# A change to a kernel

A Trainium2 kernel in Tile. Each change is traced through the code before it is run; then its result is given, and at the end why.

## The inputs

From the reference program:

~~~python
D_MODEL = 1024
BATCH = 1
SEQ = 256
DEPTH = 2
DEC_BATCH = 8
DEC_SEQ = 1
PAST_LEN = 256
PAGE_SIZE = 128
HEAD_DIM = D_MODEL // 16
HEADS_PER_GROUP = 4
ATTN_GROUPS = ((128, 1), (512, 4), (2048, 16))
N_GROUPS = len(ATTN_GROUPS)
N_HEADS = N_GROUPS * HEADS_PER_GROUP
ATTN_WIDTH = N_HEADS * HEAD_DIM
POOL_WINDOWS = (2, 4, 8, 16)
POOL_WIDTH = D_MODEL // 4
POOL_GROUP_DIM = POOL_WIDTH // len(POOL_WINDOWS)
POOL_STATE = max(POOL_WINDOWS) - 1
D_FF = ((8 * D_MODEL // 3 + 127) // 128) * 128
N_MOD = 9
IN_WIDTH = 3 * ATTN_WIDTH + POOL_WIDTH + 2 * D_MODEL
EPS = 1e-6
kernel_name = "hybrid_dilated_pool_decoder_step"
_drawn_inputs = setup_inputs
def setup_inputs(seed: int = 0) -> dict:
    key = jax.random.key(seed)
    ks = jax.random.split(key, 32)
    f32 = jnp.float32
    def nrm(k, shape, s):
        return jax.random.normal(k, shape, f32) * s
    def cshape(w):
        return (DEPTH, DEC_BATCH, min(w, PAST_LEN), HEADS_PER_GROUP, HEAD_DIM)
    w0, w1, w2 = ATTN_GROUPS[0][0], ATTN_GROUPS[1][0], ATTN_GROUPS[2][0]
    return {
        'x_prompt': nrm(ks[0], (BATCH, SEQ, D_MODEL), 1.0),
        'x_sample': nrm(ks[1], (DEC_BATCH, DEC_SEQ, D_MODEL), 1.0),
        'cache_k_g0': nrm(ks[2], cshape(w0), 1.0),
        'cache_v_g0': nrm(ks[3], cshape(w0), 1.0),
        'cache_k_g1': nrm(ks[4], cshape(w1), 1.0),
        'cache_v_g1': nrm(ks[5], cshape(w1), 1.0),
        'cache_k_g2': nrm(ks[6], cshape(w2), 1.0),
        'cache_v_g2': nrm(ks[7], cshape(w2), 1.0),
        'state_pool': nrm(ks[8], (DEPTH, DEC_BATCH, POOL_STATE, POOL_WIDTH), 1.0),
        'c_prompt': nrm(ks[9], (BATCH, D_MODEL), 1.0),
        'c_sample': nrm(ks[10], (DEC_BATCH, D_MODEL), 1.0),
        'w_ada': nrm(ks[11], (DEPTH, D_MODEL, N_MOD * D_MODEL), 0.5 * D_MODEL ** -0.5),
        'b_ada': nrm(ks[12], (DEPTH, N_MOD * D_MODEL), 0.02),
        'norm_g': 1.0 + nrm(ks[13], (DEPTH, 3, D_MODEL), 0.02),
        'ffn_w1': nrm(ks[14], (DEPTH, 2, D_MODEL, 2 * D_FF), D_MODEL ** -0.5),
        'ffn_w2': nrm(ks[15], (DEPTH, 2, D_FF, D_MODEL), D_FF ** -0.5),
        'w_in': nrm(ks[16], (DEPTH, D_MODEL, IN_WIDTH), D_MODEL ** -0.5),
        'q_norm_g': 1.0 + nrm(ks[17], (DEPTH, HEAD_DIM), 0.02),
        'k_norm_g': 1.0 + nrm(ks[18], (DEPTH, HEAD_DIM), 0.02),
        'w_oa': nrm(ks[19], (DEPTH, ATTN_WIDTH, D_MODEL), ATTN_WIDTH ** -0.5),
        'pool_w': nrm(ks[20], (DEPTH, len(POOL_WINDOWS), POOL_GROUP_DIM, POOL_GROUP_DIM), POOL_GROUP_DIM ** -0.5),
        'pool_scale': 1.0 + nrm(ks[21], (DEPTH, POOL_WIDTH), 0.02),
        'w_op': nrm(ks[22], (DEPTH, POOL_WIDTH, D_MODEL), POOL_WIDTH ** -0.5),
        'w_out': nrm(ks[23], (DEPTH, D_MODEL, D_MODEL), D_MODEL ** -0.5),
    }
def setup_inputs(seed=0):
    import zlib
    import numpy as np
    out = dict(_drawn_inputs(seed))
    spreads = {}
    factors = {'norm_g': 2.829, 'q_norm_g': 48.531, 'k_norm_g': 8.665, 'pool_scale': 8.0}
    for name, (base, spread) in spreads.items():
        noise = np.random.default_rng([zlib.crc32(name.encode()), seed]).standard_normal(out[name].shape)
        drawn = base * np.exp(spread * noise) if base else spread * noise
        out[name] = __import__('jax').numpy.asarray(drawn.astype(out[name].dtype))
    for name, factor in factors.items():
        out[name] = (out[name] * factor).astype(out[name].dtype)
    return out
~~~

## The kernel

This version passes the check below. Parts that the changes do not touch are left out, as marked.

~~~python
import heapq
from contextlib import ExitStack
import concourse.bass as bass
import concourse.tile as tile
from concourse import mybir
from concourse._compat import with_exitstack
F32 = mybir.dt.float32
F32R = mybir.dt.float32r
I32 = mybir.dt.int32
AF = mybir.ActivationFunctionType
OP = mybir.AluOpType
AX = mybir.AxisListType
PSUM = bass.MemoryType.PSUM
P = 128
D = 1024
KC = 8
FF = 2816
FC = 22
NP = 256
NS = 8
NT = NP + NS
DEPTH = 2
EPS = 1e-6
SEGS = ((0, 32), (32, 16), (48, 4))
PIECES = (([(0, 0, 13)], 0, 13), ([(0, 0, 13)], 13, 13), ([(0, 0, 6), (1, 6, 7)], 26, 13),
          ([(1, 0, 9), (2, 9, 4)], 39, 13))
ADA_RUNS = ((18, 6), (0, 6), (8, 6), (8, 6), (0, 6))
ADA_AT = ((2, 4, 6, 7, 9, 10, 12, 13, 15, 16, 18, 19, 21, 22, 24, 25, 27, 28), (),
          (61, 63, 65, 67, 69, 71, 73, 75), (95, 98, 101, 104, 107, 110, 113, 116), ())
FIRST = ((0, 4), (4, 6), (6, 8))
FIRST_LOADS = (("a", 0), ("w", 0), ("a", 1), ("w", 1), ("w", 2), ("a", 2), ("w", 3))
WARM = ((512, 14), (264, 10), (256, 10), (128, 10), (384, 8), (512, 6))
FIRST_ORDER = (("warm", 8), ("use", 0, 1), ("use", 0, 0), ("warm", 12), ("norm", 0), ("use", 1, 1),
               ("split", 0), ("warm", 3), ("use", 1, 0), ("warm", 1), ("norm", 1), ("mm", 0, 0), ("split", 1),
               ("warm", 3), ("split", 2), ("mm", 1, 0), ("mm", 0, 1), ("use", 2, 1), ("mm", 0, 2),
               ("use", 2, 0), ("mm", 1, 1), ("mm", 1, 2), ("norm", 2), ("mm", 2, 0), ("mm", 2, 2),
               ("mm", 2, 1), ("split", 3))
SLOPES = [2.0 ** (-8.0 * h / 12) for h in range(1, 13)]
C_DIST = 0
C_BO = C_DIST + 3 * 256
C_CNT = C_BO + 36
C_I2 = C_CNT + 2 * 16
C_FM = C_I2 + 64
C_G = C_FM + 2
C_PM = C_G + 16
C_BLK = C_PM + 2
C_NEG = C_BLK + 128
C_SB = C_NEG + 128
C_IW = C_SB + 55
C_LM = C_IW + 2
C_N = C_LM + 1
F_ID = 0
F_C = F_ID + 128
F_N = F_C + KC * 32
R_B = 0
R_G = R_B + DEPTH * 72
R_QG = R_G + DEPTH * 24
R_KG = R_QG + DEPTH
R_PS = R_KG + DEPTH
R_N = R_PS + DEPTH * 2
class Clock:
    LATENCY = 0.35
    def __init__(self):
        self.t, self.n, self.tasks = 0.0, 0, []
        self.free_at = {}
    def free(self, what):
        while self.free_at.get(what, 0.0) > self.t:
            yield min(self.free_at[what] - self.t, 0.3)
    def hold(self, what, eng=None):
        self.free_at[what] = eng.t + self.LATENCY if eng else 1e9
    def spawn(self, gen, delay=0.0):
        self.n += 1
        heapq.heappush(self.tasks, (self.t + delay, self.n, gen))
    def run(self, until):
        while self.tasks and self.tasks[0][0] <= until:
            _, n, gen = heapq.heappop(self.tasks)
            d = next(gen, None)
            if d is not None:
                heapq.heappush(self.tasks, (self.t + d, n, gen))
    def tick(self, dt):
        self.t += dt
        self.run(self.t)
    def drain(self):
        while self.tasks:
            self.t = max(self.t, self.tasks[0][0])
            self.run(self.t)
class Engine:
    def __init__(self, eng, clock, fixed, each):
        self.eng, self.clock, self.fixed, self.each, self.t = eng, clock, fixed, each, 0.0
    def __getattr__(self, name):
        f = getattr(self.eng, name)
        def emit(*a, **k):
            n = 1
            for d in (a[1] if name == "tensor_reduce" else a[0]).shape[1:]:
                n *= d
            self.t = max(self.t, self.clock.t + 0.2) + self.fixed + self.each * n
            return f(*a, **k)
        return emit
    def done(self):
        return max(0.0, self.t - self.clock.t) + Clock.LATENCY
class Weights:
    RAW, HI, LO = 3, 4, 4
    def __init__(self, nc, act, vec, src, extra, raw_pool, hi_pool, lo_pool, on_tile):
        self.nc, self.A, self.V = nc, act, vec
        self.rp, self.hp, self.lp = raw_pool, hi_pool, lo_pool
        self.on_tile, self.bufs = on_tile, self.HI
        self.src, self.slot, self.tiles = [], [], src.shape[0]
        for t in range(src.shape[0]):
            self.src += extra.get(t, [])
            self.slot.append(len(self.src))
            self.src.append(src[t])
        self.n = len(self.src)
        self.raw, self.hi, self.lo = {}, {}, {}
        self.loaded = self.high = self.low = self.seen = 0
    def load_to(self, n):
        while self.loaded < min(n, self.n):
            t = self.rp.tile([P, 16 * 128], F32, name="wraw")
            self.nc.sync.dma_start(t, self.src[self.loaded])
            self.raw[self.loaded] = t
            self.loaded += 1
    def half(self, i):
        return self.raw[self.slot[i // 2]][:, (i % 2) * 1024:(i % 2) * 1024 + 1024]
    def high_to(self, n):
        while self.high < min(n, 2 * self.tiles):
            i = self.high
            self.load_to(self.slot[i // 2] + 1)
            self.hi[i] = self.hp.tile([P, 1024], F32R, name="whi", bufs=self.bufs)
            self.A.copy(self.hi[i], self.half(i))
            self.high += 1
    def low_to(self, n):
        while self.low < min(n, 4 * self.tiles):
            i, c = self.low // 2, self.low % 2 * 512
            self.high_to(i + 1)
            if c == 0:
                self.lo[i] = self.lp.tile([P, 1024], F32R, name="wlo", bufs=self.bufs)
            self.V.tensor_tensor(self.lo[i][:, c:c + 512], self.half(i)[:, c:c + 512],
                                         self.hi[i][:, c:c + 512].bitcast(F32), op=OP.subtract)
            self.low += 1
    def get(self, b, ahead=True):
        t, i = b // 16, b // 8
        if ahead:
            while self.seen <= t:
                self.on_tile(self.seen)
                self.seen += 1
            self.high_to(i + self.HI)
            self.low_to(b // 4 + 2 * self.LO - 2)
            self.load_to(self.slot[t] + self.RAW)
        c = (b % 8) * 128
        return self.hi[i][:, c:c + 128], self.lo[i][:, c:c + 128]
@with_exitstack
def decoder_step_kernel(ctx: ExitStack, tc: tile.TileContext, wts, ada0, ada, xin, first_in, consts_in, sel_in,
                        params_in, poolw_in, ksamp, vsamp, state, cg0, cg1, cg2, cpool,
                        yout, rows_out, og0, og1, og2, opool):
    nc = tc.nc
    pool = lambda name, bufs, **kw: ctx.enter_context(tc.tile_pool(name=name, bufs=bufs, **kw))
    cst = pool("cst", 1)
    modp = pool("modp", 2)
    hp = pool("hp", 1)
    rawp = pool("rawp", Weights.RAW)
    hip = pool("hip", Weights.HI)
    lop = pool("lop", Weights.LO)
    adap = pool("adap", 2)
    sml = pool("sml", 2)
    ps_mm = pool("ps_mm", 3, space=PSUM)
    ps_ada = pool("ps_ada", 1, space=PSUM)
    ps_sc = pool("ps_sc", 2, space=PSUM)
    ps_tr = pool("ps_tr", 1, space=PSUM)
    ps_oo = pool("ps_oo", 1, space=PSUM)
    ctx.enter_context(tc.manual_schedule())
    clock = Clock()
    V = Engine(nc.vector, clock, 0.12, 1.04e-3)
    A = Engine(nc.scalar, clock, 0.15, 0.86e-3)
    G = Engine(nc.gpsimd, clock, 0.15, 2.2e-3)
    fc = cst.tile([P, F_N], F32, name="fc")
    nc.scalar.dma_start(fc, first_in)
    par = cst.tile([P, R_N], F32, name="par")
    nc.scalar.dma_start(par, params_in)
    x = cst.tile([P, KC, NT], F32, name="x")
    cc = cst.tile([P, C_N], F32, name="cc")
    hs = cst.tile([P, 12, P], F32R, name="hs")
    nc.gpsimd.dma_start(hs, sel_in)
    ident = fc[:, F_ID:F_ID + 128]
    ones_d = cst.tile([P, P], F32, name="ones_d")
    G.memset(ones_d, 1.0 / D)
    sc_t = fc[:, F_C:F_C + KC * 32].rearrange("p (k t) -> p k t", t=32)
    A.activation(sc_t, sc_t, AF.Silu)
    qg8 = cst.tile([P, DEPTH], F32, name="qg8")
    cst1 = ones_d[:, 0:1]
    acc = cst.tile([P, 288], F32, name="acc")
    G.memset(acc[:, NT:288], 1.0)
    mods = [modp.tile([P, 9, KC, 9], F32, name="mods") for _ in range(DEPTH)]
    ada_order = [(l, k, q) for l in range(DEPTH) for k in range(9) for q in range(4)][8:]
    in_stream, in_fill = [], []
    for n, (s_, f_) in enumerate(ADA_RUNS):
        in_stream.append([ada_order.pop(0) for _ in range(s_)])
        in_fill += [ada_order.pop(0) for _ in range(f_)]
    ada_raw = []
    ada_acc = {}
    def ada_src(l, k, q):
        return ada[(l * 9 + k) * 4 + q - 8]
    def ada_load(n, pool_, tag, bufs):
        for _ in range(n):
            if in_fill:
                a = in_fill.pop(0)
                t = pool_.tile([P, 2, 4, 256], F32, name="araw", tag=tag, bufs=bufs)
                nc.sync.dma_start(t, ada_src(*a).rearrange("p (k c n) -> p k c n", k=2, c=4))
                ada_raw.append((a, t))
    def ada_acc_tile(q, ps_pool, tag):
        if q == 0:
            ada_acc["pa"] = ps_pool.tile([P, 256], F32, name="pa", tag=tag)
        return ada_acc["pa"]
    def ada_use(n, ps_pool, tag):
        done = []
        for _ in range(min(n, len(ada_raw))):
            (l, k, q), t = ada_raw.pop(0)
            pa = ada_acc_tile(q, ps_pool, tag)
            for r in range(2):
                for c in range(4):
                    nc.tensor.matmul(pa[32 * c:32 * c + 32], sc_t[:, 2 * q + r], t[:, r, c],
                                     start=(q + r == 0), stop=(q == 3 and r == 1), tile_position=(0, 32 * c))
            clock.t += 0.93
            if q == 3:
                done.append((l, k, 0, KC, pa))
        return done
    def ada_extra(s_, a):
        ada_raw.insert(0, (a, W.raw.pop(s_).rearrange("p (k c n) -> p k c n", k=2, c=4)))
        done = ada_use(1, ps_ada, "pa")
        yield 1.5
        for d in done:
            ada_finish(*d)
    def ada_steps(l, k, m0, m1, pa):
        n = m1 - m0
        tt = sml.tile([P, KC, 32], F32, name="tt", bufs=1)
        V.transpose(tt[:, 0:n].rearrange("p m t -> p (m t)"), pa)
        yield
        dst = mods[l][:, k, m0:m1]
        b = par[:, R_B + l * 72 + k * 8 + m0:R_B + l * 72 + k * 8 + m1]
        V.tensor_tensor(dst, tt[:, 0:n, 0:9], b.unsqueeze(2).to_broadcast([P, n, 9]), op=OP.add)
        yield
        if k % 3 == 1:
            g = par[:, R_G + l * 24 + (k // 3) * 8 + m0:R_G + l * 24 + (k // 3) * 8 + m1]
            V.scalar_tensor_tensor(dst, dst, 1.0, g.unsqueeze(2).to_broadcast([P, n, 9]),
                                           op0=OP.add, op1=OP.mult)
        elif k % 3 == 2:
            V.tensor_scalar(dst, dst, 0.5, None, op0=OP.mult)
    def ada_finish(*args):
        for _ in ada_steps(*args):
            pass
    class Filler:
        def __init__(self, pool_):
            self.pool, self.n, self.step, self.done = pool_, 0, 0, []
            now["fill"] = self
        def load(self):
            if self.n < 2:
                ada_load(1, adap, "araw", 2)
            else:
                ada_load(1, self.pool, "ax", 4)
            self.n += 1
        def use(self):
            self.step += 1
            self.done += ada_use(2, ps_sc, "sc") if self.step < 3 else ada_use(2, ps_ada, "pa")
        def finish(self):
            while self.done:
                ada_finish(*self.done.pop(0))
    now = {}
    copies = []
    for kv in range(2):
        copies.append((og0[kv], cg0[kv]))
        for src, dst in ((cg1, og1), (cg2, og2)):
            for i in range(4):
                copies.append((dst[kv, :, 2 * i:2 * i + 2], src[kv, :, 2 * i:2 * i + 2]))
    copies.append((opool, cpool))
    FILL_AT = {8, 11, 14, 17, 20, 23, 36, 40, 52, 54, 55, 56, 79, 81, 83, 85, 87, 89}
    COPY_AT = ({77, 79, 81}, {25, 27, 29} | set(range(60, 92, 2)))
    def on_tile(t):
        l, u = divmod(t, wts.shape[0] // DEPTH)
        for n, a in enumerate(at_tile.get(t, [])):
            clock.spawn(ada_extra(W.slot[t + 1] - len(at_tile[t]) + n, a), 2.5)
        if u in FILL_AT and "fill" in now:
            now["fill"].load()
        if t == 1:
            nc.sync.dma_start(cc, consts_in)
        if u in COPY_AT[l] and copies:
            o, i = copies.pop(0)
            nc.sync.dma_start(o, i)
    at_tile = {}
    for run, ts in zip(in_stream, ADA_AT):
        for n, t in zip(run, ts):
            at_tile.setdefault(t, []).append(n)
    W = Weights(nc, A, V, wts, {t + 1: [ada_src(*n) for n in v] for t, v in at_tile.items()}, rawp, hip, lop, on_tile)
    def rsqrt(v, y, t, a, side=iter(())):
        V.tensor_scalar(t, v.bitcast(I32), 1, None, op0=OP.logical_shift_right)
# ... lines 293 to 297 left out
        V.tensor_tensor(a, a, v, op=OP.mult)
# ... lines 299 to 301 left out
        V.tensor_tensor(a, y, y, op=OP.mult)
        next(side, None)
        V.tensor_tensor(a, a, v, op=OP.mult)
# ... lines 305 to 307 left out
        V.scalar_tensor_tensor(y, a, 5.0, y, op0=OP.add, op1=OP.mult)
    def sumsq(m):
        if m == 0:
            A.activation(acc[:, 0:NT], x[:, 0], AF.Square)
            return
        sq = sml.tile([P, NT], F32, name="sq", bufs=4)
        A.activation(sq, x[:, m], AF.Square)
        yield 0.0 if m == KC - 1 else A.done()
        V.scalar_tensor_tensor(acc[:, 0:NT], acc[:, 0:NT], EPS * D / P if m == KC - 1 else 0.0, sq,
                                       op0=OP.add, op1=OP.add)
    def rms(side=iter(())):
        ps = ps_oo.tile([P, 288], F32, name="oo")
        nc.tensor.matmul(ps, ones_d, acc, start=True, stop=True)
        vt = sml.tile([P, 9, 32], F32, name="vt", bufs=1)
        next(side, None)
        V.transpose(vt.rearrange("p b r -> p (b r)"), ps)
        return vt
    def rms_rows(vt, side=iter(())):
        y = sml.tile([P, 9], F32, name="ny")
        rsqrt(vt[:, :, 0], y, sml.tile([P, 9], I32, name="nt"), sml.tile([P, 9], F32, name="na"), side)
        rb = sml.tile([P, 9, 32], F32, name="rb", bufs=1)
        rb = rb.rearrange("p b r -> p (b r)")
        V.transpose(rb, y.unsqueeze(2).to_broadcast([P, 9, 32]))
        return rb
    def h_samples(l, i, m0, m1):
        md = mods[l]
        n = m1 - m0
        hs = sml.tile([P, KC, NS], F32, name="hs")[:, 0:n]
        sh = md[:, 3 * i, m0:m1, 1:9]
        V.tensor_tensor(hs, x[:, m0:m1, NP:NT], md[:, 3 * i + 1, m0:m1, 1:9], op=OP.mult)
        rb, hi, lo = yield
        h, lw = hi[:, m0:m1, NP:NT], lo[:, m0:m1, NP:NT]
        V.tensor_tensor(hs, hs, rb[:, NP:NT].unsqueeze(1).to_broadcast([P, n, NS]), op=OP.mult)
        yield
        V.tensor_tensor(h, hs, sh, op=OP.add)
        yield
        V.tensor_tensor(hs, hs, sh, op=OP.add)
        V.tensor_tensor(lw, hs, h.bitcast(F32), op=OP.subtract)
    def h_scale(l, i, m, rb, t):
        V.scalar_tensor_tensor(t, x[:, m, 0:NP], mods[l][:, 3 * i + 1, m, 0:1], rb[:, 0:NP],
                                       op0=OP.mult, op1=OP.mult)
    def h_shift(l, i, m, hi, t):
        A.activation(hi[:, m, 0:NP], t, AF.Identity, bias=mods[l][:, 3 * i, m, 0:1])
    def h_low(l, i, m, hi, lo, t):
        V.scalar_tensor_tensor(lo[:, m, 0:NP], t, mods[l][:, 3 * i, m, 0:1],
                                       hi[:, m, 0:NP].bitcast(F32), op0=OP.add, op1=OP.subtract)
    def new_h():
        return hp.tile([P, KC, NT], F32R, name="h_hi"), hp.tile([P, KC, NT], F32R, name="h_lo")
    def norm_mod(l, i, pool_, fill):
        fill.use()
        smp = h_samples(l, i, 0, KC)
        def before():
            if fill.done and fill.done[0][1] == 3 * i + 1:
                yield from ada_steps(*fill.done.pop(0))
            yield
            next(smp)
        side = before()
        vt = rms(side)
        fill.use()
        fill.use()
        rb = rms_rows(vt, side)
        hi, lo = new_h()
        smp.send((rb, hi, lo))
        ts = []
        for m in range(KC):
            ts.append(pool_.tile([P, NP], F32, name="ht", tag="ft", bufs=8))
            h_scale(l, i, m, rb, ts[m])
            h_shift(l, i, m, hi, ts[m])
            if m == 0:
                next(smp)
        next(smp, None)
        for m in range(KC):
            h_low(l, i, m, hi, lo, ts[m])
        fill.finish()
        return hi, lo
    def block(ps, b, ah, first, ahead=True):
        wh, wl = W.get(b, ahead)
        nc.tensor.matmul(ps, wh, ah, start=first, stop=False)
        nc.tensor.matmul(ps, wl, ah, start=False, stop=False)
        return wh
    def mm(ps, b, ops):
        n = len(ops)
        for k, (ah, al) in enumerate(ops):
            wh = block(ps, b + k, ah, k == 0)
            nc.tensor.matmul(ps, wh, al, start=False, stop=(k == n - 1))
            clock.tick(0.342)
        return b + n
    def mm_late(chunks, ops):
        n = len(ops)
        held = []
        for k, (ah, al) in enumerate(ops):
            for ps, b in chunks:
                held.append((k, ps, block(ps, b + k, ah, k == 0), al))
        for k, ps, wh, al in held:
            nc.tensor.matmul(ps, wh, al, start=False, stop=(k == n - 1))
        clock.tick(0.34 * n * len(chunks))
        return chunks[-1][1] + n
    def act_table(f):
        t = sml.tile([P, 1], F32, name="tab")
        A.activation(t, cst1, f)
    def acc_tile():
        return ps_mm.tile([P, NT], F32, name="mm")
    def residual(l, k, m, ps):
        g = mods[l][:, k, m]
        t = sml.tile([P, NS], F32, name="rs")
        V.scalar_tensor_tensor(x[:, m, 0:NP], ps[:, 0:NP], g[:, 0:1], x[:, m, 0:NP],
                                       op0=OP.mult, op1=OP.add)
        V.tensor_tensor(t, ps[:, NP:NT], g[:, 1:9], op=OP.mult)
        V.tensor_tensor(x[:, m, NP:NT], x[:, m, NP:NT], t, op=OP.add)
        if not (l == DEPTH - 1 and k == 8):
            clock.spawn(sumsq(m), 0.0 if m == KC - 1 else 0.8)
            clock.run(clock.t)
    def ffn(l, i, b, h, nxt):
        hh, hl = h
        with tc.tile_pool(name="ffn", bufs=1) as fp:
            ah = fp.tile([P, FC, NT], F32R, name="ah")
            al = fp.tile([P, FC, NT], F32R, name="al")
            fill = Filler(fp)
            if not nxt:
                del now["fill"]
            ops = [(hh[:, k], hl[:, k]) for k in range(KC)]
            ready = []
            if l + i == 0:
                ready, b = b, 2 * KC * len(b)
            def gated(c, pg, pu, s, a):
                A.activation(s, pg, AF.Silu)
                V.tensor_tensor(a, s, pu, op=OP.mult)
                yield V.done()
                A.copy(ah[:, c], a)
                yield A.done()
                V.tensor_tensor(al[:, c], a, ah[:, c].bitcast(F32), op=OP.subtract)
            for c in range(FC):
                if c < len(ready):
                    pg, pu = ready[c]
                else:
                    pg, pu = acc_tile(), acc_tile()
                if c < len(ready):
                    pass
                elif c == 0:
                    b = mm_late([(pg, b), (pu, b + KC)], ops)
                else:
                    b = mm(pg, b, ops)
                    b = mm(pu, b, ops)
                s = fp.tile([P, NT], F32, name="fsi", tag="ft", bufs=8)
                a = fp.tile([P, NT], F32, name="fa", tag="ft", bufs=8)
                clock.spawn(gated(c, pg, pu, s, a))
                clock.run(clock.t)
            ops = [(ah[:, k], al[:, k]) for k in range(FC)]
            for m in range(KC):
                py = acc_tile()
                b = mm(py, b, ops)
                residual(l, 3 * i + 2, m, py)
                if not nxt:
                    nc.sync.dma_start(yout[:, m], x[:, m])
            if nxt:
                h = norm_mod(*nxt, fp, fill)
        return b, h
    def mixer(l, b, h):
        hh, hl = h
        mp = ctx.enter_context(ExitStack())
        mp_ = mp.enter_context(tc.tile_pool(name="mix", bufs=1))
        ax = ExitStack()
        at = ax.enter_context(tc.tile_pool(name="att", bufs=1))
        hops = [(hh[:, k], hl[:, k]) for k in range(KC)]
        fill = Filler(None)
        tg = mp_.tile([P, 16, NT], F32, name="tg")
        oh = mp_.tile([P, 6, NT], F32R, name="oh")
        ol = mp_.tile([P, 6, NT], F32R, name="ol")
        ph = mp_.tile([P, 2, NT], F32R, name="ph")
        pl = mp_.tile([P, 2, NT], F32R, name="pl")
        rows = at.tile([P, 14, NT], F32, name="rows")
        qn = tg[:, 10:16]
        n16 = 16 + NP
        sqkv = at.tile([P, 9, 64], F32, name="sqkv")
        yq = at.tile([P, NT], F32, name="yq", tag="z")
        def kv_load(src, i):
            _, s0, n = PIECES[i]
            t = at.tile([P, n * 64], F32, name="kv", bufs=2)
            nc.sync.dma_start(t, src[l, :, s0 * 64:(s0 + n) * 64])
            return t
        def qk_chunk(j, ps, ss):
            dst = qn[:, j] if j < 6 else rows[:, j - 6]
            g = qg8[:, l:l + 1] if j < 6 else par[:, R_KG + l:R_KG + l + 1]
            sq = sml.tile([P, NT], F32, name="sq", bufs=4)
            A.activation(sq, ps, AF.Square)
            A.activation(dst, ps, AF.Copy, scale=g)
            st["sq"].append(sq)
            if j % 4 < 3:
                return
# ... lines 497 to 504 left out
        def qk_norm(ss):
            v = at.tile([P, NT], F32, name="vq", tag="s", bufs=4)
            V.tensor_scalar(v, ss, EPS, None, op0=OP.add)
            t = at.tile([P, NT], I32, name="tq", tag="s", bufs=4)
            rsqrt(v, yq, t, t.bitcast(F32))
            yh, ys = [at.tile([P, NT], F32R, name="yr", tag="s", bufs=4) for _ in range(2)]
# ... lines 511 to 513 left out
            for j0 in range(0, 12, 2):
                yield from clock.free("sc")
                pb = [ps_sc.tile([P, NT], F32, name="sc") for _ in range(2)]
                for e in range(2):
                    nc.tensor.matmul(pb[e], hs[:, j0 + e], ys, start=True, stop=True)
                clock.t += 0.25
                for e in range(2):
                    j = j0 + e
                    dst = qn[:, j] if j < 6 else rows[:, j - 6]
                    V.tensor_tensor(dst, dst, pb[e], op=OP.mult)
                clock.hold("sc", V)
            st["qk"] = True
            start()
        def v_rows():
            vt = st["vt"] = at.tile([P, 2, 768], F32, name="vt")
            for c in range(0, 6, 2):
                yield from clock.free("tr")
                pt = ps_tr.tile([P, 2, 2, 128], F32, name="tr")
                for t in range(2):
                    for e in range(2):
                        nc.tensor.transpose(pt[:, t, e], rows[:, 6 + c + e, t * 128:t * 128 + 128], ident)
                clock.t += 0.65
                A.copy(vt[:, :, c * 128:c * 128 + 256].rearrange("p t (e d) -> p t e d", e=2), pt)
                clock.hold("tr", A)
        def sample():
            for src, c0, t in ((qn, 0, 0), (rows, 0, 3), (rows, 6, 6)):
                z = at.tile([P, 3, 4, 2, NS, 2], F32, name="z", tag="z")
                for e in range(2):
                    fm = cc[:, C_FM + e:C_FM + e + 1]
                    for q in range(2):
                        V.tensor_scalar(z[:, :, :, q, :, e],
                                                src[:, c0 + q:c0 + 6:2, NP:NT].unsqueeze(2).to_broadcast([P, 3, 4, NS]),
                                                fm, None, op0=OP.mult)
                yield V.done()
                yield from clock.free("tr")
                pz = ps_tr.tile([P, 3, 64], F32, name="tr")
# ... lines 550 to 555 left out
            s55 = at.tile([P, 55], F32, name="s55")
# ... lines 557 to 565 left out
            sp = at.tile([P, 3, 64], F32, name="sp")
# ... lines 567 to 569 left out
            m1 = at.tile([P, 1], F32, name="m1")
# ... lines 571 to 573 left out
            pt = ps_tr.tile([P, P], F32, name="tr")
            nc.tensor.transpose(pt, m1.to_broadcast([P, P]), ident)
            mb = at.tile([P, P], F32, name="mb")
            V.tensor_tensor(mb, pt, cc[:, C_NEG:C_NEG + 128], op=OP.add)
            nm = at.tile([P, 1], F32, name="nm")
# ... lines 579 to 581 left out
            p55 = at.tile([P, 55], F32, name="p55")
            l1 = at.tile([P, 1], F32, name="l1")
# ... lines 584 to 586 left out
            pt = ps_tr.tile([P, 1], F32, name="tr")
            nc.tensor.matmul(pt, cc[:, C_BLK:C_BLK + 128], l1, start=True, stop=True)
            rl = at.tile([P, 1], F32, name="rl")
# ... lines 590 to 592 left out
            os = at.tile([P, 3, 64], F32, name="os", tag="sp")
            o2 = at.tile([P, 64], F32, name="o2")
# ... lines 595 to 609 left out
            zo = at.tile([P, 3, 2, 64], F32, name="zo", tag="z")
# ... lines 611 to 614 left out
            po = ps_tr.tile([P, 6, NS], F32, name="tr")
            for g in range(3):
                nc.tensor.matmul(po[:, 2 * g:2 * g + 2].rearrange("p a b -> p (a b)"),
                                 zo[:, g].rearrange("p a b -> p (a b)"),
                                 cc[:, C_G:C_G + 16], start=True, stop=True)
            A.copy(oh[:, :, NP:NT], po)
            clock.hold("tr")
            yield A.done()
            V.tensor_tensor(ol[:, :, NP:NT], po, oh[:, :, NP:NT].bitcast(F32), op=OP.subtract)
            clock.hold("tr", V)
        def prompt(t, hp_):
# ... lines 626 to 630 left out
            s = [at.tile([P, 3, nk * 128], F32, name="s", bufs=4) for _ in range(2)]
            for gs in ((0, 1, 2),) if t == 0 else ((0, 1), (2,)):
                yield from clock.free("sc")
                sc = [ps_sc.tile([P, len(gs), nk * 128], F32, name="sc") for _ in range(2)]
                for i, g in enumerate(gs):
                    c = 2 * g + hp_
                    for e in range(2):
                        r = 64 * e
                        nc.tensor.matmul(sc[e][:, i], qn[r:r + 64, c, q0:q0 + 128], rows[r:r + 64, c, 0:nk * 128],
                                         start=True, stop=True, tile_position=(r, 0))
                clock.t += 0.22 * nk * len(gs) + 0.25
                for i, g in enumerate(gs):
                    d0 = C_DIST + g * 256 + (0 if t else 128)
                    for e in range(2):
                        V.scalar_tensor_tensor(s[e][:, g], cc[:, d0:d0 + nk * 128], -SLOPES[4 * g + 2 * hp_ + e],
                                                       sc[e][:, i], op0=OP.mult, op1=OP.add)
                clock.hold("sc", V)
            st["scored"] += 1
            nm = at.tile([P, 2], F32, name="pnm", bufs=2)
            l1 = at.tile([P, 2], F32, name="pl1", bufs=2)
            rl = at.tile([P, 2], F32, name="prl", bufs=2)
# ... lines 652 to 658 left out
            for e in range(2):
                sf = s[e].rearrange("p g k -> p (g k)")
                for q in range(nk):
                    yield from clock.free("tr")
                    pt = ps_tr.tile([P, 3, 128], F32, name="tr")
# ... lines 664 to 671 left out
            po = ps_oo.tile([P, 4, 128], F32, name="oo")
# ... lines 673 to 684 left out
            of = at.tile([P, 4, 128], F32, name="of", bufs=2)
# ... lines 686 to 695 left out
        def pooling():
            sm = at.tile([P, 2, NS], F32, name="sm")
            sa = at.tile([P, 2, 16 + NT], F32, name="sa")
            sb = at.tile([P, 2, 16 + NP], F32, name="sb")
            n = n16
            u = rows[:, 12:14]
            us = u[:, :, NP:NT]
            G.memset(sa[:, :, 0:16], 0.0)
            G.memset(sb[:, :, 0:16], 0.0)
            A.copy(sa[:, :, 16:17], u[:, :, 0:1])
            V.tensor_tensor(sa[:, :, 17:n], u[:, :, 1:NP], u[:, :, 0:NP - 1], op=OP.add)
            yield V.done()
            V.tensor_tensor(sb[:, :, 16:n], sa[:, :, 16:n], sa[:, :, 14:n - 2], op=OP.add)
# ... lines 709 to 712 left out
            for c in range(2):
                for r, src in ((0, sa), (64, sb)):
                    cnt = cc[r:r + 64, C_CNT + c * 16:C_CNT + c * 16 + 16]
                    V.tensor_tensor(src[r:r + 64, c, 16:32], src[r:r + 64, c, 16:32], cnt, op=OP.mult)
                    V.scalar_tensor_tensor(sa[r:r + 64, c, 16:n], src[r:r + 64, c, 16:n],
                                           cc[r:r + 64, C_IW + c:C_IW + c + 1], u[r:r + 64, c, 0:NP],
                                           op0=OP.mult, op1=OP.subtract)
                yield V.done()
# ... lines 721 to 727 left out
            yield V.done()
            yield from clock.free("sc")
            pp = [ps_sc.tile([P, NT], F32, name="sc") for _ in range(2)]
            for c in range(2):
                nc.tensor.matmul(pp[c], st["pw"][:, c], sa[:, c, 16:], start=True, stop=True)
            clock.t += 0.9
            clock.hold("sc")
            psc = [par[:, R_PS + l * 2 + c:R_PS + l * 2 + c + 1] for c in range(2)]
            for c in range(2):
                A.activation(ph[:, c], pp[c], AF.Copy, scale=psc[c])
            yield A.done()
            for c in range(2):
                V.scalar_tensor_tensor(pl[:, c], pp[c], psc[c], ph[:, c].bitcast(F32),
                                               op0=OP.mult, op1=OP.subtract)
            clock.hold("sc", V)
            st["pool"] = True
        def start():
            if st.get("qk") and st.get("v"):
                clock.spawn(v_rows())
                clock.spawn(sample())
                for i in range(4):
                    clock.spawn(prompt(i // 2, i % 2))
        st = {"scored": 0, "ended": 0, "sq": []}
        kv = []
        def kv_next():
            n = st["kvn"]
            st["kvn"] += 1
            if n < 2 * len(PIECES):
                kv.append((kv_load(ksamp if n < len(PIECES) else vsamp, n % len(PIECES)), clock.t + 6.0))
            yield
        def kv_wait():
            while not kv or kv[0][1] > clock.t:
                yield 0.3
        st["kvn"] = 0
        st["state"] = at.tile([P, 2, NS, 15], F32, name="state")
        nc.gpsimd.dma_start(st["state"], state[l])
        st["pw"] = at.tile([P, 2, P], F32, name="pw")
        nc.gpsimd.dma_start(st["pw"], poolw_in[l])
        ss = ps_oo.tile([P, NT], F32, name="oo")
        two = [acc_tile(), acc_tile()]
        b = mm_late([(two[0], b), (two[1], b + KC)], hops)
        for j in range(36):
            if j < 2:
                ps = two[j]
            else:
                ps = acc_tile()
                b = mm(ps, b, hops)
            if j in (3, 5):
                clock.spawn(kv_next())
            if j == 26:
                while not st.get("qk"):
                    clock.tick(0.2)
                nc.sync.dma_start(rows_out[l], rows)
            if j == 13:
                act_table(AF.Exp)
            if j < 12:
                clock.spawn(qk_chunk(j, ps, ss))
                clock.run(clock.t)
            elif j < 20:
                A.copy(rows[:, j - 6], ps)
                if j == 17:
                    st["v"] = True
                    start()
                if j == 19:
                    clock.spawn(pooling(), 0.5)
            else:
                while j == 30 and st["scored"] < 4:
                    clock.tick(0.2)
                A.activation(tg[:, j - 20], ps, AF.Tanh, scale=0.5)
        while not st.get("pool"):
            clock.tick(0.2)
        for m in range(KC):
            pp = acc_tile()
            b = mm(pp, b, [(ph[:, k], pl[:, k]) for k in range(2)])
            V.scalar_tensor_tensor(tg[:, 8 + m], tg[:, 8 + m], 1.0, pp, op0=OP.add, op1=OP.mult)
        clock.drain()
        ax.close()
        with tc.tile_pool(name="out", bufs=1) as op_:
            fill.pool = op_
            mh, ml = new_h()
            def merged(m):
                V.tensor_tensor(tg[:, m], tg[:, m], tg[:, 8 + m], op=OP.add)
                yield V.done()
                A.copy(mh[:, m], tg[:, m])
                yield A.done()
                V.tensor_tensor(ml[:, m], tg[:, m], mh[:, m].bitcast(F32), op=OP.subtract)
            for m in range(KC):
                pa = acc_tile()
                b = mm(pa, b, [(oh[:, k], ol[:, k]) for k in range(6)])
                V.scalar_tensor_tensor(tg[:, m], tg[:, m], 1.0, pa, op0=OP.add, op1=OP.mult)
                clock.spawn(merged(m))
                clock.run(clock.t)
            mops = [(mh[:, k], ml[:, k]) for k in range(KC)]
            act_table(AF.Silu)
            clock.drain()
            py = [acc_tile(), acc_tile()]
            b = mm_late([(py[0], b), (py[1], b + KC)], mops)
            for m in range(KC):
                if m > 1:
                    py.append(acc_tile())
                    b = mm(py[m], b, mops)
                residual(l, 5, m, py[m])
            h = norm_mod(l, 2, op_, fill)
        mp.close()
        return b, h
    hi, lo = new_h()
    ne = 1 + max(a[1] for op, *a in FIRST_ORDER if op == "mm")
    early = [(acc_tile(), acc_tile())]
    if ne > 1:
        early.append((acc_tile(), ps_tr.tile([P, NT], F32, name="tr")))
    if ne > 2:
        early.append(tuple(ps_sc.tile([P, NT], F32, name="sc") for _ in range(2)))
    with tc.tile_pool(name="start", bufs=1) as sp:
        first = {}
        def first_load(j):
            m0, m1 = FIRST[j]
            for k in (1, 0):
                n = KC * 128 * (m1 - m0)
                t = sp.tile([P, n], F32, name="a0", tag=f"a{n}",
                            bufs=2 * sum(m1 - m0 == b - a for a, b in FIRST))
                o = KC * 256 * m0 + (1 - k) * n
                nc.sync.dma_start(t, ada0[:, o:o + n])
                first[j, k] = t.rearrange("p (k c n) -> p k c n", k=KC, c=4)
        def first_use(j, k):
            m0, m1 = FIRST[j]
            pa = ps_ada.tile([P, 32 * (m1 - m0)], F32, name="pa")
            t = first.pop((j, k))
            for r in range(KC):
                for c in range(4):
                    nc.tensor.matmul(pa[32 * c:32 * c + 32], sc_t[:, r], t[:, r, c],
                                     start=(r == 0), stop=(r == KC - 1), tile_position=(0, 32 * c))
            ada_finish(0, k, m0, m1, pa)
        def first_norm(j):
            m0, m1 = FIRST[j]
# ... lines 862 to 865 left out
            ts = [sp.tile([P, NP], F32, name="ht", bufs=4) for m in range(m0, m1)]
            for m, t in zip(range(m0, m1), ts):
                h_scale(0, 0, m, rb, t)
                h_shift(0, 0, m, hi, t)
            next(smp, None)
            for m, t in zip(range(m0, m1), ts):
                h_low(0, 0, m, hi, lo, t)
        def first_products(j, *tiles):
            for t in tiles:
                for e in range(2):
                    for k in range(*FIRST[j]):
                        ps = early[t][e]
                        wh = block(ps, 16 * t + KC * e + k, hi[:, k], k == 0, False)
                        nc.tensor.matmul(ps, wh, lo[:, k], start=False, stop=(k == KC - 1))
        def first_split(t):
            if t != 2 or ne < 3:
                W.high_to(2 * t + 2)
                W.low_to(4 * t + 4)
                return
            pools = W.hp, W.lp
            W.hp, W.lp, W.bufs = sp, sp, 2
            for n in (5, 6):
                W.high_to(n)
                W.low_to(2 * n)
            W.hp, W.lp, W.bufs = *pools, W.HI
        def warm(n):
            if n:
                pw = ps_oo.tile([P, P], F32, name="oo")
                for _ in range(n):
                    nc.tensor.matmul(pw, ones_d, ones_d, start=True, stop=True)
        nc.sync.dma_start(x, xin)
        for op, j in FIRST_LOADS:
            if op == "a":
                first_load(j)
            else:
                W.load_to(j + 1)
        for m in range(KC):
            for _ in sumsq(m):
                pass
        wr = sp.tile([P, 512], F32R, name="wr")
        G.memset(wr.bitcast(F32), 1.0)
        for n, c in WARM:
            pw = ps_oo.tile([P, n], F32, name="oo")
# ... lines 909 to 914 left out
        for op, *a in FIRST_ORDER:
            {"warm": warm, "use": first_use, "norm": first_norm, "split": first_split, "mm": first_products}[op](*a)
    b, h = early, (hi, lo)
    for l in range(DEPTH):
        b, h = ffn(l, 0, b, h, (l, 1))
        b, h = mixer(l, b, h)
        b, h = ffn(l, 2, b, h, (l + 1, 0) if l + 1 < DEPTH else None)
        if l + 1 == DEPTH:
            for o, i in copies:
# ... lines 924 to 952 left out
    same = (p[:, None] % 32) == (p[None, :] % 32)
# ... lines 954 to 963 left out
def _first(call):
    import numpy as np
    f = np.zeros((P, F_N), np.float32)
    f[:, F_ID:F_ID + 128] = np.eye(P)
    ct = np.zeros((P, KC, 32), np.float32)
    ct[:, :, :9] = call.T.reshape(KC, P, 9).transpose(1, 0, 2)
    f[:, F_C:] = ct.reshape(P, -1)
    return f
def _sample_rows(caches, l):
    import numpy as np
    out = []
    for g, (s0, n) in enumerate(SEGS):
        a = caches[g][l][:, ::(1, 4, 16)[g]]
        a = a.reshape(NS, 4, n, 2, 2, 64).transpose(1, 3, 0, 4, 2, 5)
        out.append(a.reshape(P, n, 64))
    return np.concatenate(out, axis=1)
def kernel(**inputs):
# ... lines 981 to 986 left out
    def blocks(w, order):
        k, m = w.shape
        t = w.reshape(k // P, P, m // P, P)
        return t.transpose(*order)
    def tiles(w):
        w = w.reshape(-1, 16, P, P)
        return w.transpose(0, 2, 1, 3).reshape(-1, P, 2048)
    stream = []
    for l in range(DEPTH):
        for f in range(2):
            w1 = a["ffn_w1"][l, f].reshape(KC, P, 2, FC, P).transpose(3, 2, 0, 1, 4)
            w2 = blocks(a["ffn_w2"][l, f], (2, 0, 1, 3))
            if f == 1:
                stream.append(tiles(blocks(a["w_in"][l], (2, 0, 1, 3))))
                stream.append(tiles(blocks(a["w_op"][l], (2, 0, 1, 3))))
                stream.append(tiles(blocks(a["w_oa"][l], (2, 0, 1, 3))))
                stream.append(tiles(blocks(a["w_out"][l], (2, 0, 1, 3))))
            stream.append(tiles(w1))
            stream.append(tiles(w2))
    wts = np.concatenate(stream, axis=0)
    wa = a["w_ada"].reshape(DEPTH, KC, P, 9, 8, 4, 32)
# ... lines 1008 to 1016 left out
    par[:, R_QG:R_KG] = np.tile(a["q_norm_g"], (1, 2)).T
    par[:, R_KG:R_PS] = np.tile(a["k_norm_g"], (1, 2)).T
# ... lines 1019 to 1047 left out
    for name, v in ins.items():
        v = np.ascontiguousarray(v)
        arrays[f"in_{name}_dram"] = v
        args.append(nc.dram_tensor(f"in_{name}_dram", v.shape, f32, kind="ExternalInput").ap())
    for name, shape in outs.items():
        args.append(nc.dram_tensor(f"out_{name}_dram", shape, f32, kind="ExternalOutput").ap())
# ... lines 1054 to 1057 left out
    y = got["y"].transpose(1, 0, 2).reshape(D, NT).T
    y_p, y_s = y[:NP].reshape(1, NP, D), y[NP:].reshape(NS, 1, D)
    rows = got["rows"].transpose(0, 2, 1, 3).reshape(DEPTH, 14 * P, NT).transpose(0, 2, 1)
    kv = [rows[:, :, :768].reshape(DEPTH, NT, 3, 4, 64), rows[:, :, 768:1536].reshape(DEPTH, NT, 3, 4, 64)]
    u = rows[:, :, 1536:]
    prompt, sample = [], []
    for g in range(3):
        keep = (128, 256, 256)[g]
        for i in range(2):
            prompt.append(kv[i][:, None, NP - keep:NP, g])
            new = kv[i][:, NP:, g][:, :, None]
            old = got[f"og{g}"][i].reshape(DEPTH, NS, (127, 256, 256)[g], 4, 64)
            sample.append(np.concatenate([old, new], axis=2))
    pool_p = u[:, None, NP - 15:NP]
    pool_s = np.concatenate([got["opool"].reshape(DEPTH, NS, 14, 256), u[:, NP:][:, :, None]], axis=2)
    out = [y_p, y_s, *prompt, pool_p, *sample, pool_s]
    return tuple(np.ascontiguousarray(o) for o in out)
~~~

## The check

Each version is built for the chip and then run in the instruction-level simulator with its race detector on. The run must end, and the outputs must be finite and agree with the reference within bounds. A version can fail by a data race, a semaphore race, a deadlock, NaN or inf, wrong values, a read of memory that it has not written, or a refusal by the build. The simulator fills memory that was never written with NaN and refuses most reads of bytes that still belong to an earlier tile. Tile gives a tile its slot at its first write; tiles of one tag take their slots in the order in which the code first writes them, while other ready work may be reordered; a deadlock over slots is found when the kernel is built.

## Change 1, to the kernel above

~~~diff
--- before.py
+++ after.py
@@ -24,9 +24,9 @@
 SEGS = ((0, 32), (32, 16), (48, 4))
 PIECES = (([(0, 0, 13)], 0, 13), ([(0, 0, 13)], 13, 13), ([(0, 0, 6), (1, 6, 7)], 26, 13),
           ([(1, 0, 9), (2, 9, 4)], 39, 13))
-ADA_RUNS = ((18, 6), (0, 6), (8, 6), (8, 6), (0, 6))
-ADA_AT = ((2, 4, 6, 7, 9, 10, 12, 13, 15, 16, 18, 19, 21, 22, 24, 25, 27, 28), (),
-          (61, 63, 65, 67, 69, 71, 73, 75), (95, 98, 101, 104, 107, 110, 113, 116), ())
+ADA_RUNS = ((15, 7), (0, 7), (5, 7), (10, 7), (0, 6))
+ADA_AT = ((4, 6, 7, 9, 11, 13, 15, 16, 18, 20, 22, 23, 25, 27, 29), (),
+          (61, 64, 67, 70, 73), (95, 97, 99, 101, 103, 106, 109, 112, 115, 118), ())
 FIRST = ((0, 4), (4, 6), (6, 8))
 FIRST_LOADS = (("a", 0), ("w", 0), ("a", 1), ("w", 1), ("w", 2), ("a", 2), ("w", 3))
 WARM = ((512, 14), (264, 10), (256, 10), (128, 10), (384, 8), (512, 6))
@@ -209,11 +209,16 @@
         if q == 0:
             ada_acc["pa"] = ps_pool.tile([P, 256], F32, name="pa", tag=tag)
         return ada_acc["pa"]
-    def ada_use(n, ps_pool, tag):
+    def ada_use(n, ps_pool=None):
         done = []
         for _ in range(min(n, len(ada_raw))):
             (l, k, q), t = ada_raw.pop(0)
-            pa = ada_acc_tile(q, ps_pool, tag)
+            if ps_pool:
+                pa = ada_acc_tile(q, ps_pool, "pa")
+            elif len(ada_raw) >= 3 - q:
+                pa = ada_acc_tile(q, ps_sc, "sc")
+            else:
+                pa = ada_acc_tile(q, ps_ada, "pa")
             for r in range(2):
                 for c in range(4):
                     nc.tensor.matmul(pa[32 * c:32 * c + 32], sc_t[:, 2 * q + r], t[:, r, c],
@@ -224,7 +229,7 @@
         return done
     def ada_extra(s_, a):
         ada_raw.insert(0, (a, W.raw.pop(s_).rearrange("p (k c n) -> p k c n", k=2, c=4)))
-        done = ada_use(1, ps_ada, "pa")
+        done = ada_use(1, ps_ada)
         yield 1.5
         for d in done:
             ada_finish(*d)
@@ -248,17 +253,16 @@
             pass
     class Filler:
         def __init__(self, pool_):
-            self.pool, self.n, self.step, self.done = pool_, 0, 0, []
+            self.pool, self.n, self.done = pool_, 0, []
             now["fill"] = self
         def load(self):
             if self.n < 2:
                 ada_load(1, adap, "araw", 2)
             else:
-                ada_load(1, self.pool, "ax", 4)
+                ada_load(1, self.pool, "ax", 5)
             self.n += 1
-        def use(self):
-            self.step += 1
-            self.done += ada_use(2, ps_sc, "sc") if self.step < 3 else ada_use(2, ps_ada, "pa")
+        def use(self, n):
+            self.done += ada_use(n)
         def finish(self):
             while self.done:
                 ada_finish(*self.done.pop(0))
@@ -270,7 +274,7 @@
             for i in range(4):
                 copies.append((dst[kv, :, 2 * i:2 * i + 2], src[kv, :, 2 * i:2 * i + 2]))
     copies.append((opool, cpool))
-    FILL_AT = {8, 11, 14, 17, 20, 23, 36, 40, 52, 54, 55, 56, 79, 81, 83, 85, 87, 89}
+    FILL_AT = {8, 11, 14, 17, 20, 23, 26, 36, 40, 53, 54, 55, 56, 57, 77, 79, 81, 83, 85, 87, 89}
     COPY_AT = ({77, 79, 81}, {25, 27, 29} | set(range(60, 92, 2)))
     def on_tile(t):
         l, u = divmod(t, wts.shape[0] // DEPTH)
@@ -353,24 +357,23 @@
                                        hi[:, m, 0:NP].bitcast(F32), op0=OP.add, op1=OP.subtract)
     def new_h():
         return hp.tile([P, KC, NT], F32R, name="h_hi"), hp.tile([P, KC, NT], F32R, name="h_lo")
-    def norm_mod(l, i, pool_, fill):
-        fill.use()
+    def norm_mod(l, i, fill, chunk):
+        fill.use(2)
         smp = h_samples(l, i, 0, KC)
         def before():
-            if fill.done and fill.done[0][1] == 3 * i + 1:
+            if fill.done:
                 yield from ada_steps(*fill.done.pop(0))
             yield
             next(smp)
         side = before()
         vt = rms(side)
-        fill.use()
-        fill.use()
+        fill.use(5)
         rb = rms_rows(vt, side)
         hi, lo = new_h()
         smp.send((rb, hi, lo))
         ts = []
         for m in range(KC):
-            ts.append(pool_.tile([P, NP], F32, name="ht", tag="ft", bufs=8))
+            ts.append(chunk(m))
             h_scale(l, i, m, rb, ts[m])
             h_shift(l, i, m, hi, ts[m])
             if m == 0:
@@ -448,8 +451,8 @@
                 else:
                     b = mm(pg, b, ops)
                     b = mm(pu, b, ops)
-                s = fp.tile([P, NT], F32, name="fsi", tag="ft", bufs=8)
-                a = fp.tile([P, NT], F32, name="fa", tag="ft", bufs=8)
+                s = fp.tile([P, NT], F32, name="fsi", tag="ft", bufs=5)
+                a = fp.tile([P, NT], F32, name="fa", tag="ft", bufs=5)
                 clock.spawn(gated(c, pg, pu, s, a))
                 clock.run(clock.t)
             ops = [(ah[:, k], al[:, k]) for k in range(FC)]
@@ -460,7 +463,7 @@
                 if not nxt:
                     nc.sync.dma_start(yout[:, m], x[:, m])
             if nxt:
-                h = norm_mod(*nxt, fp, fill)
+                h = norm_mod(*nxt, fill, lambda m: ah[:, m, 0:NP].bitcast(F32))
         return b, h
     def mixer(l, b, h):
         hh, hl = h
@@ -827,7 +830,7 @@
                     py.append(acc_tile())
                     b = mm(py[m], b, mops)
                 residual(l, 5, m, py[m])
-            h = norm_mod(l, 2, op_, fill)
+            h = norm_mod(l, 2, fill, lambda m: op_.tile([P, NP], F32, name="ht", bufs=8))
         mp.close()
         return b, h
     hi, lo = new_h()
~~~

### Trace

1. The diff, in order.
 - `ADA_RUNS`/`ADA_AT`: new split of the 64 ada pieces between stream and fill.
 - `ada_use`: picks PSUM tag "sc" or "pa" from `len(ada_raw)`; `ada_extra` follows.
 - `Filler`: "ax" 4 to 5 buffers; `use(n)` replaces the step counter.
 - `FILL_AT`: seven loads per phase.
 - `norm_mod`: `use(2)` then `use(5)`; `before` takes any finished group; "ht" comes from `chunk`.
 - `ffn`: tag "ft" 8 to 5 buffers; scratch becomes `ah[:, m, 0:NP].bitcast(F32)`.
 - `mixer`: "ht" from `op_` with 8 buffers.

2. Do the counts still cover every piece? Stream plus fill is 22+7+12+17+6 = 64 = 72-8. `ADA_AT` lengths are 15, 0, 5, 10, 0. A layer has 92 tiles: 0-32, 33-58 and 59-91. `FILL_AT` gives 7 in each phase. Fills total 34; the last mixer finds only six, and `if in_fill` absorbs the seventh call. Closed.

3. Are the modulations written before use? Run 0 streams k=2,3,4 and q=0..2 of k=5. Its fill is (0,5,3), (0,6,0..3), (0,7,0..1).
 - Norm (0,1) reads k=3,4, which are streamed.
 - Norm (0,2) begins with (0,7,2),(0,7,3), so k=7 is in `fill.done`, and `before` runs `ada_steps` before `next(smp)` reads it.
 - Norm (1,0) begins with (1,1,2),(1,1,3), likewise.
 - Norm (1,1) has k=4 and (1,3,1..3) streamed, (1,3,0) being the last fill piece of norm (1,0); norm (1,2) begins with (1,7,2),(1,7,3).
 - Gates 2, 5 and 8 finish before their residuals.
 Closed by the order of `fill.use(2)`, `before` and `fill.finish()`.

4. Does `smp.send` still meet a started generator? The taken branch needs four `next(side)` calls. Part of `rsqrt` is left out. The old condition was already true at norm (1,2), where (1,7,3) ended k=7, so the same branch and the same number of calls ran there. Closed.

5. Can an open accumulation lose its bank? In norm (0,1), (0,6,0) leaves 5 pieces, so it takes "sc". (0,7,0) leaves 1, so it takes "pa", after k=5's `V.transpose(..., pa)` was emitted by the first `next(side)` in `rms`. (0,7,0..1) then stays in `ps_ada` through a mixer that has no extras. Norm (0,2) puts (0,8,0) in "sc" (4 left) and (1,0,0) in "pa", after k=7's transpose. In the last mixer (1,8,0) leaves 3 and takes "sc". The Trainium skill says a `first_mm` clears its bank × quadrants; the open group is alone in its bank. Closed.

6. Raw ring of 3: does an extra leave before its slot is wanted? For adjacent tiles 6 and 7, the extra is used 2.5 after tile 6 starts. The load two tiles ahead comes after 8 blocks, 8×0.342 = 2.74. There are no triples, and no extra falls in an `mm_late` tile (33, 59, 92, 125). Closed.

7. "ax" and `op_`: loads n=2..6 are five tiles in five buffers. Tile 53 is inside `w_oa` (52-54), after `fill.pool = op_`. Closed.

8. Is the `ah` scratch legal? `h_scale` on VectorE writes an SBUF F32 view of equal bytes; ScalarE and VectorE read it afterwards. The matmuls of the second product read `ah` earlier in program order, so Tile orders the overwrite. Nothing multiplies `ah` after that. Closed.

9. Space in the `ffn` phase. Printed pools outside it: cst and mods 28,768, h 16,896, raw 24,576, hi/lo 32,768, adap 16,384, sml about 8,576; that is 127,968. `ffn` now has 46,464 + 5×1,056 + 5×8,192 = 92,704, total 220,672. The old start phase already used 65,536 + 4,096 + 2,048 + 16,384 = 88,064, total 216,032, which exceeds the skill's approximate 208 KiB. So the builder's actual limit is not derivable here; the item stays open and unranked.

10. "ft" with five buffers. Each chunk makes `s` and `a`. `s` ends with the first step of `gated`; `a` ends only with `V.tensor_tensor(al[:, c], a, ...)`, after `yield V.done()` and `yield A.done()`. Is `a` short-lived at the start? `V.done()` is `max(0.0, self.t - self.clock.t)` plus 0.35. The printed start phase issues VectorE work through `Engine`, yet no printed line of it ticks the clock.

11. `V.t` at the first chunk, summed from 0.12 + 1.04e-3·n:
 - seven sums of 264: 2.8
 - six `ada_finish`: 2.6
 - sixteen half-splits of 512 at 0.652: 10.4
 - eight `h_scale` and eight `h_low` at 0.386: 6.2
 - samples, `rms`, `rsqrt`: about 4 (partly left out)
 The sum is near 26, of which about 22 is wholly printed, against a clock near 0. So `gated(0)` yields about 26.9, and the copy of a0 is emitted only when the clock reaches that.

12. The loop by hand. c=0,1,2 are ready chunks with no tick: a0, a1 and a2 are written, s0, s1, s2 are released; a2 can take s0's place. c=3 ticks 16×0.342 = 5.47; s3 and a3 take the two free slots, and s3 is released. c=4 ends near 10.9, or 11.9 with one extra at tile 4. Live are a0, a1, a2, a3, since none of their subtracts is emitted. s4 takes the fifth slot. a4 then needs a slot, but s4 is freed only by the very instruction that writes a4.

13. Was this closed with eight buffers? Chunk c needs c live `a` plus two, so c=6 needs exactly 8. c=7 comes at 5×5.47 plus four extras, near 31, while a0's subtract is emitted near 27.9. It fitted. With five the limit is c=3, and release comes some 15 clock units too late; counting only the printed 22, the gap is still about 10.

14. Could reordering rescue a4? `tc.manual_schedule()` is in force and `Clock` exists to place instructions. In emission order, a4's write stands on VectorE ahead of al0's subtract, which is the read that frees a0. Each waits for the other. The left-out lines of `first_norm` and of the warm-up could advance the clock; nothing printed does.

15. Weighing: modulation order, PSUM groups and the new scratch close. The first fault met is the five-slot "ft" ring in the first `ffn`, at c=4 with a0-a3 and s4 live. The forecast is a slot deadlock found at build. Doubt remains over the left-out start lines, the scheduler's freedom and the space limit.

Verdict before the run: it deadlocks (chance of passing: 34 in 100).

### Result

The version deadlocked.

~~~text
DeadlockException: Deadlock detected!
Tile fa_902 (needed by I-904, InstTensorTensor from kernel.py::97) is waiting for a slot of tag 'ft' of pool 'ffn' (bufs=5); all of that tag's slots are held by fa_744, fa_748, fa_752, fa_827, fsi_901.
Tile wraw_1012 (needed by I-1013, InstDMACopy from kernel.py::118) is waiting for a slot of tag 'wraw' (without tag= or offset=, a tile's tag is its name) of pool 'rawp' (bufs=3); all of that tag's slots are held by wraw_870, wraw_910, wraw_938.
Tile mm_973 (needed by I-978, InstMatmult from kernel.py::388) is waiting for a slot of tag 'mm' (without tag= or offset=, a tile's tag is its name) of pool 'ps_mm' (bufs=3); all of that tag's slots are held by mm_831, mm_905, mm_906.
If the tiles on a line above must be live at the same time, raise bufs= for their tag or give some of them another tag.
  line 1057, in kernel: with _tile.TileContext(nc) as tc:
~~~

## Trying a fix

Step 12 found this fault: `fa_902` is a4; `fa_744`, `fa_748`, `fa_752`, `fa_827` and `fsi_901` are a0 to a3 and s4. The `wraw` and `mm` lines are likely consequences. Synchronising `clock` after the start phase removes step 11's delay and keeps `bufs=5`.

~~~diff
--- before.py
+++ after.py
@@ -918,4 +918,5 @@
         for op, *a in FIRST_ORDER:
             {"warm": warm, "use": first_use, "norm": first_norm, "split": first_split, "mm": first_products}[op](*a)
+    clock.tick(V.done())
     b, h = early, (hi, lo)
     for l in range(DEPTH):
~~~

The clock now starts the first `ffn` past `V.t`. At c=3, a0 to a2, s3 and a3 may fill all five slots. The subtracts of a0 to a2 then follow near 6 to 8 units, ahead of c=4 near 11. Later phases have at most two delayed chunks, which fit. No buffer is added, so the total stays 220,672. That unproven space limit, and left-out start lines, are the remaining risk. Chance of passing: 80 in 100.

The patched version was refused by the build.

~~~text
DOES NOT COMPILE: [INTERNAL_ERROR] [NCC_INLA001] Unhandled exception with message: === BIR verification failed ===
Reason: Instruction output is consumed by FP32r matmult I-2184 but is not rounded to FP32r
Instruction: I-3046
Opcode: TensorScalarPtr
Instruction Source: (TensorScalarPtr: I-3046)Source Kernel "kernel:"File "kernel.py",line 97
Output index: 0
Argument AP:
Access Pattern: [[5808,128],[1,256]]
Offset: 0
Memory Location: {ah_741}@SB<0,136288>(128x23232)#Internal DebugInfo: <ah_741||[128, 22, 264]>
[cut]
~~~

### A second try, on top of the first

The slot deadlock is gone, so the first cause held; a fault it hid now shows. The build refuses I-3046, a `TensorScalarPtr` writing 256 elements at offset 0 of `ah_741`, because FP32r matmult I-2184 consumes that tensor. Change 1's `lambda m: ah[:, m, 0:NP].bitcast(F32)` makes `h_scale` write unrounded F32 there; step 8 checked only order and bytes. Writing F32R would round `t` before both `h_shift` and `h_low`, so the scratch has to be F32 storage outside `ah` and `al`. The norm's `fill.use(2)` and `fill.use(5)` consume all seven pieces, including the five "ax" tiles, before `h_scale` is emitted. One [P, KC, NP] tile takes 8×256×4 = 8,192 bytes, exactly one "ax" slot. The mixer's `ht` is already separate F32 storage.

~~~diff
--- before.py
+++ after.py
@@ -464,5 +464,6 @@
                     nc.sync.dma_start(yout[:, m], x[:, m])
             if nxt:
-                h = norm_mod(*nxt, fill, lambda m: ah[:, m, 0:NP].bitcast(F32))
+                ht = fp.tile([P, KC, NP], F32, name="ht", tag="ax", bufs=5)
+                h = norm_mod(*nxt, fill, lambda m: ht[:, m])
         return b, h
     def mixer(l, b, h):
~~~

`h_scale` no longer writes a tensor read by an FP32r matmul. The sixth "ax" tile waits only for ada matmuls already emitted, so its slot can be freed, and all eight `ht` slices live in it together. The `ffn` total stays 92,704 bytes, and `t` keeps full F32. The verifier may have stopped at its first complaint, and race and value checks have not yet run; those are the remaining risks. Chance of passing: 86 in 100.

The patched version passed the check.

The pass confirms that the clock line and the "ax" scratch together clear both refusals and that `ffn` space fits; the first try had tested the clock line alone, which removed the deadlock, but the "ax" scratch was not tested without it. The new waits were not printed, and the patched version was not run on a chip. The first try's account of c=3 was too late: by the printed costs, and with the left-out lines unseen, the subtracts of a0 to a2 are emitted near 4.4 to 5.1 units, while c=3's products still tick, so s3 and a3 do not have to share the ring with a0 to a2. The patch cures both faults and keeps the five-slot rings. It gives up `ah` as scratch, and `h_scale` now also waits for an "ax" slot. A separate F32 tag would do too, for 8,192 bytes more, if they fit.

## Why change 1 failed

Rule, from the code and the first message: under `tc.manual_schedule()`, when all slots of a tag are held, a tile whose write precedes, on the same engine or through a chain of waits, every access that could free one of them never gets a slot. The kernel printed first has the same waits; eight slots protected it, since chunk 6 needs exactly eight and chunk 7 comes after a0's release.

Second rule, from the second message: a computed result written as plain F32 into a tile that an FP32r matmul consumes is refused, even where the written values are scratch and the matmuls have already read the tile. The earlier kernel was protected by a separate F32 tile for `ht`.

On a chip. The build stops while the instructions are being ordered, so no program exists and nothing reaches a chip.

The trace in hindsight. The forecast of a slot deadlock was right, and step 12 decided it. Steps 11 and 13 recount: 2.8, 2.6, 10.4 and 6.2 make 22.0, and five chunks plus four extras come to 31.1.

Step 8 closed too early. Its order and byte sizes hold, but the F32 write into `ah` is refused by the build, a fault that the deadlock hid. Step 15 repeats the error where it counts the new scratch as closed.

Step 6's list "(33, 59, 92, 125)" is incomplete: `mm_late` also falls on tiles 55, 147 and 151. No extra falls there, so its conclusion holds.

Step 4, part of step 11 (the "about 4") and step 14 touch left-out lines. The first result removes step 14's doubt that unseen lines advance the clock enough.

Step 9's space doubt is settled by the pass: the patched version keeps the `ffn` total of 92,704 and builds.

To carry over. When a change lowers `bufs=` for a tag whose last reader is emitted by a delayed task, compute when the modelled clock releases that reader, and count the live tiles in emission order at each new first write, starting where the engine's modelled backlog is largest. When it reuses a matmul operand as scratch, check the dtype of each write as well as order and size.
